# A change to a kernel

A Trainium2 kernel in raw Bass. Each change is traced through the code before it is run; then its result is given, and at the end why.

## The inputs

From the reference program:

~~~python
D_MODEL = 1024
BATCH = 1
SEQ = 512
DEPTH = 2
N_MIXERS = 2
N_CONV = (DEPTH + 1) // 2
N_ATTN = DEPTH // 2
CONV_WIDTH = 31
N_HEADS = 16
HEAD_DIM = D_MODEL // N_HEADS
BLOCK_Q = 128
PEER_HEADS = 8
PEER_DQ = 256
PEER_DQH = PEER_DQ // 2
N_KEYS = 128
N_EXPERTS = N_KEYS * N_KEYS
PEER_TOPK = 16
PEER_CHUNK = 128
ADA_CHUNKS = 6
EPS = 1e-6
kernel_name = 'hybrid_conv_stickbreak_peer_adaln'
_drawn_inputs = setup_inputs
def setup_inputs(seed: int = 0) -> dict:
    key = jax.random.key(seed)
    ks = jax.random.split(key, 24)
    D = D_MODEL
    n = jax.random.normal
    f = jnp.float32
    inv = D ** -0.5
    return {
        'x': n(ks[0], (BATCH, SEQ, D), f),
        'c': n(ks[1], (BATCH, D), f),
        'ada_w': n(ks[2], (DEPTH, D, ADA_CHUNKS * D), f) * (0.5 * inv),
        'ada_b': n(ks[3], (DEPTH, ADA_CHUNKS * D), f) * 0.01,
        'norm_mix_g': 1.0 + 0.02 * n(ks[4], (DEPTH, D), f),
        'norm_ffn_g': 1.0 + 0.02 * n(ks[5], (DEPTH, D), f),
        'cv_w_in': n(ks[6], (N_CONV, D, 2 * D), f) * inv,
        'cv_b_in': n(ks[7], (N_CONV, 2 * D), f) * 0.01,
        'cv_w_dw': n(ks[8], (N_CONV, CONV_WIDTH, D), f) * CONV_WIDTH ** -0.5,
        'cv_b_dw': n(ks[9], (N_CONV, D), f) * 0.01,
        'cv_ln_g': 1.0 + 0.02 * n(ks[10], (N_CONV, D), f),
        'cv_ln_b': n(ks[11], (N_CONV, D), f) * 0.01,
        'cv_w_out': n(ks[12], (N_CONV, D, D), f) * inv,
        'cv_b_out': n(ks[13], (N_CONV, D), f) * 0.01,
        'sb_w_qkv': n(ks[14], (N_ATTN, D, 3 * N_HEADS * HEAD_DIM), f) * inv,
        'sb_w_o': n(ks[15], (N_ATTN, N_HEADS * HEAD_DIM, D), f) * (N_HEADS * HEAD_DIM) ** -0.5,
        'pk_w_q': n(ks[16], (DEPTH, D, PEER_HEADS * PEER_DQ), f) * inv,
        'pk_keys': n(ks[17], (DEPTH, PEER_HEADS, 2, N_KEYS, PEER_DQH), f) * PEER_DQH ** -0.5,
        'pk_u': n(ks[18], (DEPTH, N_EXPERTS, D), f) * inv,
        'pk_v': n(ks[19], (DEPTH, N_EXPERTS, D), f),
        'final_g': 1.0 + 0.02 * n(ks[20], (D,), f),
    }
def setup_inputs(seed=0):
    import zlib
    import numpy as np
    out = dict(_drawn_inputs(seed))
    spreads = {}
    factors = {'norm_mix_g': 2.736,
     'cv_b_in': 4.221,
     'cv_b_dw': 3.205,
     'cv_ln_g': 2.922,
     'cv_ln_b': 4.126,
     'cv_b_out': 3.014,
     'final_g': 2.939}
    for name, (base, spread) in spreads.items():
        noise = np.random.default_rng([zlib.crc32(name.encode()), seed]).standard_normal(out[name].shape)
        drawn = base * np.exp(spread * noise) if base else spread * noise
        out[name] = __import__('jax').numpy.asarray(drawn.astype(out[name].dtype))
    for name, factor in factors.items():
        out[name] = (out[name] * factor).astype(out[name].dtype)
    return out
~~~

## The kernel

This version passes the check below. Parts that the changes do not touch are left out, as marked.

~~~python
from contextlib import ExitStack, contextmanager
import concourse.bass as bass
from concourse import mybir
F32 = mybir.dt.float32
I32 = mybir.dt.int32
U32 = mybir.dt.uint32
U16 = mybir.dt.uint16
BF16 = mybir.dt.bfloat16
ALU = mybir.AluOpType
ACT = mybir.ActivationFunctionType
AX = mybir.AxisListType
P = 128
D = 1024
SEQ = 512
DEPTH = 2
KB = D // P
TILES = SEQ // P
HALF = 2 * P
WIDTH = 31
HEADS = 16
HD = D // HEADS
PAIRS = HEADS // 2
PH = 8
NK = 128
TOPK = 16
PICKS = PH * TOPK
# ... lines 27 to 31 left out
NC = 256
CHUNK = KB * NC
UR = 8
VR = 4
BATCH = 8
BATCHES = PICKS // BATCH
ROUNDS = 2
ROUND = NK // ROUNDS
GROUP = 8
GROUPS = HALF // GROUP
SPARE = 2
QUAD = 4
PER_BATCH = NK // (2 * BATCHES)
# ... lines 45 to 52 left out
STRIP = 32
STRIPS = P // STRIP
# ... lines 55 to 60 left out
CHAIN = ([("glu", 0, h, i) for h in range(2) for i in range(8)] +
# ... lines 62 to 75 left out
OF_ADA = {_a: _n for _n, _a in enumerate(ADA)}
SH1, SC1, G1, SH2, SC2, G2 = range(0, ADA_CHUNKS, D // NC)
class Steps:
    def __init__(self, engine, sem, met):
        self.engine, self.sem, self.met, self.count, self.static = engine, sem, met, 0, 0
    def apart(self):
        self.engine.sem_inc(self.met, 1)
    def __call__(self, instruction):
        instruction.then_inc(self.sem, 1)
        self.count = self.count + 1
        self.static += 1
        self.engine.wait_ge(self.sem, self.count)
    def behind(self, instruction):
        instruction.then_inc(self.sem, 1)
        self.engine.wait_ge(self.sem, self.count)
        self.count = self.count + 1
        self.static += 1
    def free(self, instruction):
        instruction.then_inc(self.sem, 1)
        self.count = self.count + 1
        self.static += 1
# ... lines 97 to 106 stand in the diff
assert GROUP * ROUND <= 512 and BATCHES % 2 == 0 and SPARE * QUAD == GROUP and QUAD * ROUND == HALF
def build(nc, a, out):
    with ExitStack() as ctx:
        def sb(name, shape, dt=F32):
            return ctx.enter_context(nc.sbuf_tensor(name, shape, dt))
        def ps(name):
            return ctx.enter_context(nc.psum_tensor(name, [P, 512], F32))
        def sem(name):
            return ctx.enter_context(nc.semaphore(name))
        x = sb("x", [P, TILES, D])
        mod_rows = sb("mod_rows", [P, 3 * D])
        g1_row = mod_rows[:, 0:D]
        g2_row = sb("g2_row", [P, D])
        u_rows = sb("u_rows", [P, UR, D])
        v_rows = sb("v_rows", [P, VR, D])
# ... lines 122 to 125 left out
        region = sb("region", [P, (SPARE + ROUND) * HALF])
# ... lines 127 to 132 left out
        ident = sb("ident", [P, P])
# ... lines 134 to 142 left out
        iota_keys = sb("iota_keys", [P, NK])
# ... lines 144 to 158 left out
        gate_max = sb("gate_max", [P, 2, 2, PH])
        gate_sum = sb("gate_sum", [P, 2, 2, PH])
        gate_inv = sb("gate_inv", [P, 2, 2, PH])
        xn = scratch[:, 0:D]
        qs = scratch[:, D:2 * D].rearrange("p (s n) -> p s n", s=2)
        y_tmps = scratch[:, 2 * D:3 * D].rearrange("p (c n) -> p c n", c=2)
        y_tmp = scratch[:, 2 * D + 512:3 * D]
        hot2 = scratch[:, 0:2 * GROUP * NK].rearrange("p (s t n) -> p s t n", s=2, t=GROUP)
        hot1 = scratch[:, 2 * GROUP * NK:2 * GROUP * (NK + ROUND)].rearrange("p (s t n) -> p s t n", s=2, t=GROUP)
# ... lines 168 to 173 stand in the diff
               [u_rows[:, i:i + 2, :].rearrange("p r n -> p (r n)") for i in range(0, UR, 2)] + ada_slots)
        sub_keys = u_rows[:, 0:2, :].rearrange("p r n -> p (r n)")
        scores = [u_rows[:, 2:6, :].rearrange("p r n -> p (r n)").rearrange("p (t n) -> p t n", t=2),
                  v_rows[:, 0:4, :].rearrange("p r n -> p (r n)").rearrange("p (t n) -> p t n", t=2)]
        h_w = u_rows[:, 6:8, :].rearrange("p r n -> p (r n)").rearrange("p (k t) -> p k t", k=KB)
        columns_of = [h_t, h_w]
        keys_t = region[:, 0:4096].rearrange("p (k t) -> p k t", k=KB)
        values = region[:, 4096:8192].rearrange("p (t n) -> p t n", t=TILES)
        q_t = region[:, 8192:10240].rearrange("p (k t) -> p k t", k=KB)
        room = [[region[:, 10240 + i * 2048:10240 + (i + 1) * 2048] for i in range(3)],
                [r.rearrange("p r n -> p (r n)") for r in (u_rows[:, 2:4, :], v_rows[:, 0:2, :], u_rows[:, 4:6, :])]]
        beta_of, stay_of = ([r[i].rearrange("p (e t n) -> p e t n", e=2, t=2) for r in room] for i in (0, 2))
        a_t_of = [r[1].rearrange("p (e j q) -> p e j q", e=2, q=HALF) for r in room]
        PAST = WIDTH - 1
        LONG = PAST + SEQ
        u_t = region[:, 0:KB * LONG].rearrange("p (k t) -> p k t", k=KB)
        c_ts = [region[:, 4336 + i * 2048:6384 + i * 2048].rearrange("p (k t) -> p k t", k=KB) for i in range(2)]
        ln_rstd = region[:, 8432:8688]
        b_out_row = region[0:1, 8704:9728]
        c_sq = region[:, 12800:14848].rearrange("p (k t) -> p k t", k=KB)
        final_row = region[:, 0:1024]
        rank_room = [region[:, 10240:12288], u_rows[:, 2:4, :].rearrange("p r n -> p (r n)")]
        chosen_of = [r[:, 1024:1536].bitcast(BF16).rearrange("p (k n) -> p k n", k=TOPK) for r in rank_room]
        gates_0 = region[:, SPARE * HALF:].rearrange("p (i t) -> p i t", t=HALF)
        gates_1 = region[:, 0:ROUND * HALF].rearrange("p (q i r) -> p q i r", i=ROUND, r=QUAD)
        out_e = [ps(f"out_e{i}") for i in range(4)]
        acc = [ps("acc0"), ps("acc1")]
        mid = [ps("mid0"), ps("mid1")]
        turned = [acc[0], acc[1], mid[1]]
        UNITS = 2 * HEADS
        AFTER = FIRST
        PROJECTED = ((0, 1), (2,), (3, 4), (5,), (6, 7), (8,), (), ())
        def keys_seen(tt):
# ... lines 207 to 212 stand in the diff
            return cols[:, at:at + size] if i is None else cols[:, i + at:i + at + n]
        cols_in, b_out_in, final_in, keys_in = map(sem, ("cols_in", "b_out_in", "final_in", "keys_in"))
        x_in = [sem(f"x_in{h}") for h in range(2)]
        consts_ready = sem("consts_ready")
        weights_in = [sem(f"weights_in{i}") for i in range(2)]
        bias_in = sem("bias_in")
        now_in = [sem(f"now_in{i}") for i in range(NOW)]
        now_used = sem("now_used")
        ada_in = [sem(f"ada_in{i}") for i in range(2)]
        late_in = [sem(f"late_in{i}") for i in range(2)]
        late_used = sem("late_used")
        spare_in = [sem(f"spare_in{i}") for i in range(SPARES)]
        acc_full, acc_free, ada_used = sem("acc_full"), sem("acc_free"), sem("ada_used")
        c_silu_ready, c_pad_ready, strips_ready, ada_full, ada_ready, cols_full, rows_full, mod_ready, rows_ready, back_full = map(
            sem, ("c_silu_ready", "c_pad_ready", "strips_ready", "ada_full", "ada_ready", "cols_full", "rows_full", "mod_ready",
                  "rows_ready", "back_full"))
        root_ready, rstd_ready, xn_ready, xn_t_full, h_t_ready, h_rows_ready = map(
            sem, ("root_ready", "rstd_ready", "xn_ready", "xn_t_full", "h_t_ready", "h_rows_ready"))
        conv_ready, mean_full, centred, squared, var_full, dev_ready, normed, silu_ready = map(
            sem, ("conv_ready", "mean_full", "centred", "squared", "var_full", "dev_ready", "normed", "silu_ready"))
        scores_full, scores_ready = map(sem, ("scores_full", "scores_ready"))
# ... lines 234 to 239 stand in the diff
        u_in = [sem(f"u_in{i}") for i in range(UR)]
        v_in = [sem(f"v_in{i}") for i in range(VR)]
        u_used, v_used = sem("u_used"), sem("v_used")
        dots_ready, gelu_ready, acts_ready, x_dense, x_gather = map(
            sem, ("dots_ready", "gelu_ready", "acts_ready", "x_dense", "x_gather"))
        utab_in = [sem(f"utab_in{i}") for i in range(2)]
        vtab_in = [sem(f"vtab_in{i}") for i in range(2)]
        picks_t_full, picks_t_ready, hots_ready, hots_marked, hots_weighed, gates_full, gates_ready = map(
            sem, ("picks_t_full", "picks_t_ready", "hots_ready", "hots_marked", "hots_weighed", "gates_full", "gates_ready"))
        e_dots_full, e_gelu_ready, e_act_ready, vtab_used = map(
            sem, ("e_dots_full", "e_gelu_ready", "e_act_ready", "vtab_used"))
        act_steps, dve_steps, pool_steps = sem("act_steps"), sem("dve_steps"), sem("pool_steps")
        pool_waits_met, dve_waits_met = sem("pool_waits_met"), sem("dve_waits_met")
        last_root_ready, out_ready, stored = sem("last_root_ready"), sem("out_ready"), sem("stored")
        LAST = (2, 3, 0, 1)
        CREDIT = 2
        U_CREDIT, V_CREDIT = BATCH, BATCH
        def full(stage, l, h, i):
            return NUMBER[stage, l, h, i] + 1
        def free(stage, l, h, i):
            return CREDIT + NUMBER[stage, l, h, i] + 1
        def half_no(l, h):
            return 2 * l + h
        def norm_no(l, h, which, tt):
            return ((l * 2 + which) * 2 + (1 - h if l and not which else h)) * 2 + tt
        def normed_rows(h, which, tt):
            return h_rows[:, tt, :] if which and h else xn
        N_NORMS = 4 * 2 * DEPTH
# ... lines 268 to 273 stand in the diff
        def _(sp):
            sp.dma_start(cols[:, :], a["cols"]).then_inc(cols_in, 16)
            src = {("ada", 0): a["ada0"], ("ada", 1): a["ada1"], ("glu", 0): a["w_in"], ("out", 0): a["w_out"],
                   ("pk", 0): a["pk0"], ("qkv", 1): a["w_qkv"], ("out", 1): a["w_o"], ("pk", 1): a["pk1"]}
            def load(n):
                stage, l, h, i = CHAIN[n]
                if (stage, l, h) == ("qkv", 1, 1) and i in AHEAD:
                    sp.wait_ge(vtab_used, l * NK - 1 + n % 2)
                elif n >= 2:
# ... lines 283 to 285 left out
                sp.dma_start(weights[:, n % 2, :], src[stage, l][i, :, :]).then_inc(weights_in[n % 2], 16)
            def load_ada(l, i):
                n = OF_ADA[l, i]
                sp.wait_ge(*((ada_used, n - 1) if n >= 2 else (now_used, NOW)))
                sp.dma_start(ada_slots[n % 2], src["ada", l][i, :, :]).then_inc(ada_in[n % 2], 16)
# ... lines 291 to 297 left out
            def tables(l):
# ... lines 299 to 301 left out
                def v_in_(i, s):
                    sp.dma_start(weights[:, s, D:2 * D], a["pk_v"][bass.ds((i + l * NK) * NK, NK), :]).then_inc(vtab_in[s], 16)
# ... lines 304 to 332 left out
            for n in range(len(CHAIN)):
# ... lines 334 to 336 left out
                at = CHAIN[n]
# ... lines 338 to 345 left out
                if at[:3] == ("pk", 0, 1) and at[3] < SPARES:
                    sp.dma_start(spare_slots[at[3]], a["ada1"][ADA_CHUNKS - LATE - SPARES + at[3], :, :]).then_inc(spare_in[at[3]], 16)
# ... lines 348 to 354 left out
            sp.wait_ge(e_act_ready, DEPTH * NK)
# ... lines 356 to 361 left out
        def _(pool):
            steps = Steps(pool, pool_steps, pool_waits_met)
            steps(nc.gpsimd.memset(ident[:, :], 0.0))
            steps(nc.gpsimd.affine_select(out=ident[:, :], in_=ident[:, :], compare_op=ALU.not_equal, fill=1.0,
                                          base=0, pattern=[[-1, P]], channel_multiplier=1))
            steps(nc.gpsimd.memset(keep_past[:, :], 1.0))
            steps(nc.gpsimd.affine_select(out=keep_past[:, :], in_=keep_past[:, :], compare_op=ALU.is_gt, fill=0.0,
                                          base=0, pattern=[[-1, P]], channel_multiplier=1))
            steps(nc.gpsimd.memset(not_past[:, :], 0.0))
            steps(nc.gpsimd.affine_select(out=not_past[:, :], in_=not_past[:, :], compare_op=ALU.is_gt, fill=1.0,
                                          base=0, pattern=[[-1, P]], channel_multiplier=1))
# ... lines 373 to 378 left out
            def stage_indices(q, b, par, dst):
                steps(nc.gpsimd.tensor_copy(idx_now[:, dst, par, :], pick_idx[:, q % 2, bass.ds(b * BATCH, BATCH)]))
            def u_row(q, b, par, r):
                pool.wait_ge(u_used, (b + q * BATCHES) * BATCH + (r + 1 + U_CREDIT - UR))
                steps.apart()
                nc.gpsimd.indirect_dma_start(u_rows[:, r, :], None, a["pk_u"], bass.IndirectOffsetOnAxis(
                    ap=idx_now[:, 0, par, r:r + 1], axis=0)).then_inc(u_in[r], 16)
            def v_row(q, b, par, r):
                pool.wait_ge(v_used, (b + q * BATCHES) * BATCH + (r + 1 + V_CREDIT - VR))
                steps.apart()
                nc.gpsimd.indirect_dma_start(v_rows[:, r % VR, :], None, a["pk_v"], bass.IndirectOffsetOnAxis(
                    ap=idx_now[:, 1, par, r:r + 1], axis=0)).then_inc(v_in[r % VR], 16)
            def indices(q, b, par, dst):
                pool.wait_ge(*((u_used, (b + q * BATCHES) * BATCH + (1 + U_CREDIT - BATCH)) if dst == 0 else
# ... lines 393 to 399 stand in the diff
                for r in range(BATCH):
# ... lines 401 to 406 stand in the diff
                nc.gpsimd.iota(iota_places, pattern=[[1, TOPK], [0, 4 * TOPK]], base=0, channel_multiplier=0,
                               allow_small_or_imprecise_dtypes=True).then_inc(iota_ready, 1)
            def look_up(l, h, head):
                number = PK[l, h] + head
                tt_op, ts_op, copy = nc.gpsimd.tensor_tensor, nc.gpsimd.tensor_scalar, nc.gpsimd.tensor_copy
                chosen = chosen_of[h]
                here = slice(head * TOPK, (head + 1) * TOPK)
                pool.wait_ge(found, number + 1)
                steps(copy(top_f[:, :, :, :], top_i[:, number % 3]))
                for tc in range(4):
                    lists = chosen[:, :, tc * TOPK:(tc + 1) * TOPK]
                    steps.free(tt_op(lists, lists, top_f[:, tc // 2, tc % 2, :].unsqueeze(2).to_broadcast([P, TOPK, TOPK]), ALU.mult))
                steps.settle()
# ... lines 420 to 431 left out
            def mask_past(pair):
                for e in range(2):
                    for tt in range(2):
                        pool.wait_ge(sigs_ready, UNITS + 4 * pair + 2 * e + tt + 1)
                        n = keys_seen(tt)
                        for rows, fill in ((stay_of, 1.0), (beta_of, 0.0)):
                            own = rows[pair % 2][:, e, tt, n - P:n]
                            last = nc.gpsimd.affine_select(out=own, in_=own, compare_op=ALU.is_gt, fill=fill, base=0,
                                                           pattern=[[-1, P]], channel_multiplier=1)
                        last.then_inc(masked, 1)
            for q in range(2 * DEPTH):
                if q % 2 == 0:
                    l = q // 2
                    number_places(l)
                    for h in range(2):
                        for head in range(PH):
                            if (l, h, head) == (1, 0, AFTER):
# ... lines 449 to 459 stand in the diff
                both(q, BATCHES - 1, 1, (q + 1, 0) if q % 2 == 0 else None)
        @block.tensor
        def _(pe):
            pe.sem_inc(acc_free, CREDIT)
            pe.sem_inc(scores_ready, CREDIT)
            pe.sem_inc(gates_ready, CREDIT)
            pe.sem_inc(gates_full, CREDIT)
            pe.wait_ge(consts_ready, 1)
            def chunk_in(stage, l, h, i):
# ... lines 469 to 471 left out
                return weights[:, n % 2, :], acc[m % 2]
# ... lines 473 to 512 left out
            def ada_chunk(n, chunk, to, first):
                window = STRIP - 1 - n
                for k in range(KB):
                    at = k % STRIPS * STRIP
# ... lines 517 to 520 left out
            def beside(stage, l, h, i):
                for layer, n in BESIDE.get((stage, l, h, i), ()):
                    at = OF_ADA[layer, n]
                    pe.wait_ge(ada_in[at % 2], 16 * (at // 2 + 1))
                    ada_chunk(n, ada_slots[at % 2], out_e[1 - layer], n == (0 if layer else NOW)).then_inc(ada_used, 1)
# ... lines 526 to 571 left out
            def score(l, h, i, bank=None):
                n = i + PK[l, h]
                to = mid[i % 2] if bank is None else bank
                pe.wait_ge(acc_free, free("pk", l, h, i))
                pe.wait_ge(scores_ready, n + 1)
                for tt in range(2):
                    for c in range(2):
                        at = tt * 2 * NK + c * NK
                        last = nc.tensor.matmul(to[:, at:at + NK], qs[:, i % 2, c * HALF + tt * P:c * HALF + (tt + 1) * P],
                                                sub_keys[:, i * (2 * NK) + c * NK:i * (2 * NK) + (c + 1) * NK], start=True, stop=True)
                last.then_inc(scores_full, 1)
# ... lines 583 to 610 left out
            def first_attention():
                def logits(pair):
                    if pair % 2 == 0:
                        pe.wait_ge(acc_free, free("qkv", 1, 0, 4 + pair // 2))
# ... lines 615 to 633 left out
                def pair_out(pair):
                    if pair % 2 == 0:
                        pe.wait_ge(acc_free, free("qkv", 1, 0, 8 + pair // 2))
# ... lines 637 to 658 left out
            def second_attention():
                pe.wait_ge(acc_free, free("qkv", 1, 1, QKV[-1]))
# ... lines 661 to 706 left out
            def peer(l):
                pe.wait_ge(scores_ready, PK[l, 1] + PH + CREDIT)
                pe.wait_ge(looked_up, PK[l, 0] + PH)
                pe.wait_ge(picks_ready, 4 * l + 2)
                pe.wait_ge(ada_ready, 3)
                pe.wait_ge(h_rows_ready, 2 * l + 2)
# ... lines 713 to 739 stand in the diff
                                                start=True, stop=True)
                    last.then_inc(gates_full, 1)
                def u_block(pair, s):
                    pe.wait_ge(utab_in[s], pair * 16 + (dense_no(l, 0) // 2 + 1) * 16)
                    n = pair * 2 + (dense_no(l, 0) + s)
                    if type(n) is not int or n >= 2:
                        pe.wait_ge(e_gelu_ready, n - 1)
                    for k in range(KB):
                        last = nc.tensor.matmul(acc[s][:, 0:HALF], weights[:, s, k * P:(k + 1) * P], h_t[:, k, :],
                                                start=k == 0, stop=k == KB - 1)
                    last.then_inc(e_dots_full, 1)
                def v_block(pair, s, stop=False):
                    pe.wait_ge(vtab_in[s], pair * 16 + (dense_no(l, 0) // 2 + 1) * 16)
                    pe.wait_ge(e_act_ready, pair * 2 + (dense_no(l, 0) + s + 1))
                    for tt in range(2):
                        for c in range(2):
                            last = nc.tensor.matmul(out_e[2 * tt + c][:, :], e_act[:, s, tt * P:(tt + 1) * P],
# ... lines 757 to 765 stand in the diff
                    for n in range(2):
                        u_block(i * 2 + n, 1)
                        gates_group(i + GROUPS // 2, n)
                        v_block(i * 2 + n, 0)
                        u_block(i * 2 + (n + 1), 0)
                        v_block(i * 2 + n, 1)
                with pe.Fori((ROUNDS - 1) * ROUND // 2, NK // 2 - 1) as pair:
# ... lines 773 to 775 left out
                u_block(NK // 2 - 1, 1)
                v_block(NK // 2 - 1, 0)
                v_block(NK // 2 - 1, 1, True)
            pe.wait_ge(c_pad_ready, 1)
            for i in range(NOW):
                pe.wait_ge(now_in[i], 16)
                ada_chunk(i, now[i], out_e[0], i == 0).then_inc(now_used, 1)
# ... lines 783 to 825 left out
            for n in range(LATE):
                pe.wait_ge(late_in[n % 2], 16 * (n // 2 + 1))
                ada_chunk(ADA_CHUNKS - LATE + n, weights[:, n % 2, :], out_e[0], False).then_inc(late_used, 1)
# ... lines 829 to 856 left out
        def _(act):
# ... lines 858 to 861 left out
            def roots(h, t, ready=lambda tt: None):
# ... lines 863 to 865 left out
                nc.scalar.activation(root[:, h, :], sumsq[:, h, :], ACT.Sqrt, scale=1.0 / D, bias=eps_col[:, :]).then_inc(root_ready, 1)
            def scaled(h, which, tt):
                nc.scalar.activation(normed_rows(h, which, tt), x[:, 2 * h + tt, :], ACT.Copy, scale=rstd[:, h, tt:tt + 1]).then_inc(xn_ready, 1)
            def squares(l, h, which):
                if which:
                    act.wait_ge(acc_free, free("out", l, h, 3))
# ... lines 872 to 907 left out
            def glu(h, i):
                m = NUMBER["glu", 0, h, i]
                act.wait_ge(acc_full, full("glu", 0, h, i))
# ... lines 911 to 927 left out
            def take(h, j, kind):
                i = kind * 4 + j
                m = NUMBER["qkv", 1, h, i]
                act.wait_ge(acc_full, full("qkv", 1, h, i))
# ... lines 932 to 934 left out
                nc.scalar.activation(to, two, ACT.Copy).then_inc(acc_free, 1)
            def first_attention():
                def sigmoids(pair):
                    for e in range(2):
                        for tt in range(2):
                            n = (tt + 1) * P
                            act.wait_ge(z_full, 4 * pair + 3 + e)
                            for to, sign in ((stay_of, -1), (beta_of, 1)):
                                last = nc.scalar.activation(to[pair % 2][:, e, tt, 0:n], out_e[2 * e][:, tt * P:tt * P + n], ACT.Sigmoid,
                                                            scale=sign * HD ** -0.5)
# ... lines 945 to 953 left out
                def pair_out(pair):
                    act.wait_ge(o_full, pair + 1)
                    nc.scalar.activation(q_t[:, pair, :], mid[pair % 2][:, 0:HALF], ACT.Copy).then_inc(o_ready, 1)
# ... lines 957 to 967 left out
            def second_attention():
                def sigmoids(pair):
                    for e in range(2):
                        for tt in range(2):
                            n = keys_seen(tt)
                            act.wait_ge(z_full, UNITS + 4 * pair + 2 * tt + e + 1)
                            for to, sign in ((stay_of, -1), (beta_of, 1)):
                                last = nc.scalar.activation(to[pair % 2][:, e, tt, 0:n], out_e[2 * e + tt][:, 0:n], ACT.Sigmoid,
                                                            scale=sign * HD ** -0.5)
# ... lines 977 to 985 left out
                def pair_out(pair):
                    act.wait_ge(o_full, PAIRS + pair + 1)
                    nc.scalar.activation(q_t[:, pair, :], mid[0][:, 0:HALF], ACT.Copy).then_inc(o_ready, 1)
                act.wait_ge(looked_up, PK[1, 0] + FIRST)
# ... lines 990 to 997 left out
            def take_q(l, h, i):
                act.wait_ge(acc_full, full("pk", l, h, i))
                nc.scalar.activation(qs[:, i % 2, :], acc[NUMBER["pk", l, h, i] % 2][:, :], ACT.Copy).then_inc(acc_free, 1)
            def take_scores(l, h, i, bank=None):
                act.wait_ge(scores_full, PK[l, h] + i + 1)
# ... lines 1003 to 1005 left out
            def select(l, h, heads=range(PH), between={}):
                for i in heads:
# ... lines 1008 to 1012 left out
                    if i in between:
                        between[i]()
                if not (l and h):
                    take_scores(l, h, heads[-1])
            def take_back(l, tt):
                act.wait_ge(back_full, 2 * l + tt + 1)
                for c in range(2):
                    last = nc.scalar.activation(h_rows[:, tt, c * 512:(c + 1) * 512], out_e[2 + c][:, :], ACT.Copy)
# ... lines 1021 to 1023 left out
                    j = 2 * half_no(l, h) + tt
                    act.wait_ge(best_ready, j + 1)
                    nc.scalar.activation(pick_gate[:, h, tt, :], pick_gate[:, h, tt, :], ACT.Exp).then_inc(exp_ready, 1)
            def row_gelu(q, b):
                act.wait_ge(dots_ready, b + (q * BATCHES + 1))
                at = bass.ds(b * BATCH, BATCH)
# ... lines 1030 to 1044 stand in the diff
                        act.wait_ge(e_act_ready, i * 4 + (dense_no(l, 0) + 2 * s + 1))
# ... lines 1046 to 1066 stand in the diff
                    def blocks(b):
                        for n in range(PER_BATCH):
                            act.wait_ge(e_dots_full, b * PER_BATCH + (dense_no(l, g) + n + 1))
                            nc.scalar.activation(e_act[:, n % 2, :], acc[n % 2][:, 0:HALF], ACT.Gelu).then_inc(e_gelu_ready, 1)
                            if g == 0 and n % 2:
                                take_gates(1, b, n // 2)
                    with act.Fori(0, BATCHES - 1) as b:
                        blocks(b)
                        row_gelu(q, b + 1)
                    blocks(BATCHES - 1)
                    if g == 0:
                        row_gelu(q + 1, 0)
            def ada(part):
                act.wait_ge(ada_full, part + 1)
                nc.scalar.activation(ada_rows[:, :], out_e[part % 2][:, 0:NC], ACT.Copy).then_inc(ada_ready, 1)
# ... lines 1082 to 1148 left out
        def _(dve):
            steps = Steps(dve, dve_steps, dve_waits_met)
            tt_op, ts_op = nc.vector.tensor_tensor, nc.vector.tensor_scalar
# ... lines 1152 to 1168 left out
            def residual(l, h, i):
                m = NUMBER["out", l, h, i]
                dve.wait_ge(acc_full, full("out", l, h, i))
                dve.wait_ge(acc_free, free("out", l, h, i) - 1)
                at = slice(i * NC, (i + 1) * NC)
                both = y_tmp[:, :].rearrange("p (t n) -> p t n", t=2)
# ... lines 1175 to 1177 left out
                tt_op(to, to, both, ALU.add).then_inc(acc_free, 1)
                dve.wait_ge(acc_free, free("out", l, h, i))
            def conv(h, i, taps):
                if taps[0] == 0:
                    for k in (2 * i, 2 * i + 1):
                        dve.wait_ge(acc_free, free("glu", 0, h, k))
# ... lines 1184 to 1197 left out
            wide = [P, KB // 2, HALF]
# ... lines 1199 to 1209 left out
            def attention(h):
                def head_weights(head, par, e):
                    keys = [(2 * h + tt + 1) * P for tt in range(2)]
                    stay, beta = stay_of[par], beta_of[par]
                    for tt, n in enumerate(keys):
# ... lines 1215 to 1217 left out
                        dve.wait_ge(sigs_ready, head * 2 + (tt + 1))
                        own = slice(n - P, n)
# ... lines 1220 to 1225 left out
                    for tt, n in enumerate(keys):
                        if tt:
                            steps.settle()
                        tt_op(beta[:, e, tt, 0:n - 1], beta[:, e, tt, 0:n - 1], stay[:, e, tt, 1:n], ALU.mult).then_inc(a_ready, 1)
# ... lines 1230 to 1242 left out
            def choose(h, number):
                if number:
                    dve.wait_ge(looked_up, number)
                if number % (2 * PH) == 0:
                    dve.wait_ge(iota_ready, number // (2 * PH) + 1)
                steps.behind(tt_op(chosen_of[h], place_i[:, :, :, :].rearrange("p t c i -> p (t c i)").unsqueeze(1)
                                   .to_broadcast([P, TOPK, 4 * TOPK]), iota_places, ALU.is_equal))
            def rank(l, h, head, between=None, marked=False):
# ... lines 1251 to 1261 left out
                def list_(tt, c):
                    at = head * (2 * NK) + c * NK
# ... lines 1264 to 1269 left out
                dve.wait_ge(scores_ready, number + 1 + CREDIT)
# ... lines 1271 to 1325 left out
            def u_dot(q, b, r):
                dve.wait_ge(u_in[r], (b + q * BATCHES) * 16 + 16)
                stt_op(out=u_rows[:, r, :], in0=u_rows[:, r, :], scalar=1.0, in1=h_rows[:, q % 2, :], op0=ALU.mult, op1=ALU.mult,
                       accum_out=dots[:, bass.ds(b * BATCH + r, 1)]).then_inc(u_used, 1)
            def dots_done(q, b):
                dve.wait_ge(u_used, (b + q * BATCHES) * BATCH + (BATCH + U_CREDIT))
                dve.sem_inc(dots_ready, 1)
            def weigh(q, b):
                dve.wait_ge(gelu_ready, b + (q * BATCHES + 1))
                at = bass.ds(b * BATCH, BATCH)
                tt_op(acts[:, at], acts[:, at], pick_gate[:, 1, q % 2, at], ALU.mult).then_inc(acts_ready, 1)
                dve.wait_ge(acts_ready, b + (q * BATCHES + 1))
            def v_add(q, b, r):
                n = (b + q * BATCHES) * BATCH + r
                dve.wait_ge(v_in[r % VR], (b + q * BATCHES) * (16 * BATCH // VR) + 16 * (r // VR + 1))
                dve.wait_ge(v_used, n + V_CREDIT)
                stt_op(out=y[:, :], in0=v_rows[:, r % VR, :], scalar=acts[:, bass.ds(b * BATCH + r, 1)], in1=y[:, :],
                       op0=ALU.mult, op1=ALU.add).then_inc(v_used, 1)
            def add_gather(g, c):
                half = slice(c * 512, (c + 1) * 512)
# ... lines 1346 to 1352 stand in the diff
                    wide = [P, GROUP, ROUND]
                    full = [P, GROUP, NK]
                    steps.free(tt_op(hot1[:, s, :, :], iota_keys[:, ROUND:2 * ROUND].unsqueeze(1).to_broadcast(wide),
                                     pick_t[:, 0, tokens].unsqueeze(2).to_broadcast(wide), ALU.is_equal))
                    steps.behind(tt_op(hot2[:, s, :, :], iota_keys[:, :].unsqueeze(1).to_broadcast(full),
# ... lines 1358 to 1384 stand in the diff
                    steps(nc.vector.memset(y[:, :], 0.0))
                    dve.wait_ge(gates_ready, (l * ROUNDS + g + 1) * GROUPS + CREDIT)
                    def four(b, after):
                        weigh(q, b)
                        for n in range(PER_BATCH):
                            e_now = e_act[:, n % 2, :]
                            if g == 0:
                                gate = region[:, bass.ds(b * (PER_BATCH * HALF) + (SPARE + n) * HALF, HALF)]
                            else:
                                gate = gates_1[:, :, bass.ds(b * PER_BATCH + n, 1), :]
                                e_now = e_now.rearrange("p (q r) -> p q r", r=QUAD).unsqueeze(2)
                            dve.wait_ge(e_gelu_ready, b * PER_BATCH + (dense_no(l, g) + n + 1))
                            tt_op(e_now, e_now, gate, ALU.mult).then_inc(e_act_ready, 1)
# ... lines 1398 to 1409 left out
                    dve.wait_ge(gates_full, (l + 1) * ROUNDS * GROUPS + CREDIT)
# ... lines 1411 to 1413 left out
            def add_dense(l, tt):
                dve.wait_ge(vtab_used, (l + 1) * NK)
                for c in range(2):
                    steps.behind(tt_op(y_tmps[:, c, :], out_e[2 * tt + c][:, :], g2_row[:, c * 512:(c + 1) * 512], ALU.mult))
                for c in range(2):
                    half = slice(c * 512, (c + 1) * 512)
# ... lines 1420 to 1424 left out
            nc.vector.tensor_copy(c_pad[:, :, STRIP - 1:STRIP], c_act[:, :].unsqueeze(2)).then_inc(c_pad_ready, 1)
# ... lines 1426 to 1549 left out
~~~

## The check

Each version is built for the chip and then run in the instruction-level simulator with its race detector on. The run must end, and the outputs must be finite and agree with the reference within bounds. A version can fail by a data race, a semaphore race, a deadlock, NaN or inf, wrong values, a read of memory that it has not written, or a refusal by the build. The simulator fills memory that was never written with NaN and refuses most reads of bytes that still belong to an earlier tile.

## Change 1, to the kernel above

~~~diff
--- before.py
+++ after.py
@@ -97,10 +97,10 @@
     def settle(self):
         self.engine.wait_ge(self.sem, self.count)
     @contextmanager
-    def loop(self, times, per):
+    def loop(self, times, per, start=0):
         base, static = self.count, self.static
-        with self.engine.Fori(0, times) as i:
-            self.count = i * per + base
+        with self.engine.Fori(start, start + times) as i:
+            self.count = i * per + (base - start * per)
             yield i
             assert self.static - static == per, (self.static - static, per)
         self.count, self.static = base + times * per, static + times * per
@@ -168,6 +168,8 @@
         y = mod_rows[:, 0:D]
         pick_t = mod_rows[:, D:D + 3 * HALF].rearrange("p (m t) -> p m t", m=3)
         e_act = mod_rows[:, 2 * D:2 * D + 2 * HALF].rearrange("p (s t) -> p s t", s=2)
+        pool_hot2 = mod_rows[:, 2 * D:3 * D].rearrange("p (t n) -> p t n", t=GROUP)
+        pool_hot1 = region[:, 0:GROUP * ROUND].rearrange("p (t n) -> p t n", t=GROUP)
         ada_slots = [v_rows[:, i:i + 2, :].rearrange("p r n -> p (r n)") for i in range(0, VR, 2)]
         spare_slots = [region[:, at:at + CHUNK] for at in (0, 2048, 4336, 6384, 12800, 14848)]
         now = ([weights[:, i, :] for i in range(2)] +
@@ -207,6 +209,7 @@
             return (2 + tt + 1) * P
         first_banks = [mid, [acc[1], out_e[3]]]
         first_turned = [out_e[2:4], acc]
+        turned_picks = [out_e[0][:, 0:HALF], out_e[0][:, HALF:2 * HALF], acc[0][:, HALF:2 * HALF]]
         mean, var = out_e[1][:, 0:HALF], out_e[2][:, 0:HALF]
         def col(name, i=None, n=1):
             at, size = COLS[name]
@@ -234,6 +237,7 @@
         found, looked_up, best_ready, exp_ready, picks_ready = map(
             sem, ("found", "looked_up", "best_ready", "exp_ready", "picks_ready"))
         masked = sem("masked")
+        pool_hots_ready = sem("pool_hots_ready")
         iota_ready = sem("iota_ready")
         z_full, sigs_ready, a_ready, a_t_full, a_t_ready, o_full, o_ready = map(
             sem, ("z_full", "sigs_ready", "a_ready", "a_t_full", "a_t_ready", "o_full", "o_ready"))
@@ -268,6 +272,15 @@
         PK = {(l, h): half_no(l, h) * 8 for l in range(DEPTH) for h in range(2)}
         quarters = [slice(0, KB // 2), slice(KB // 2, KB)]
         block = ctx.enter_context(nc.Block())
+        FOURTH = 4
+        ITERS = GROUPS // FOURTH
+        OWN = GROUPS - ITERS
+        def own_no(n):
+            return n // FOURTH * (FOURTH - 1) + n % FOURTH
+        def group_of(m):
+            return m // (FOURTH - 1) * FOURTH + m % (FOURTH - 1)
+        def by_pool(n):
+            return n % FOURTH == FOURTH - 1
         def dense_no(l, g, i=0):
             return (l * ROUNDS + g) * ROUND + i
         @block.sync
@@ -393,7 +406,7 @@
                                (v_used, (b + q * BATCHES) * BATCH + (1 + V_CREDIT - BATCH))))
                 steps.apart()
                 stage_indices(q, b, par, dst)
-            def both(q, b, par, after):
+            def both(q, b, par, after, between={}):
                 indices(q, b, par, 1)
                 if after:
                     indices(*after, 1 - par, 0)
@@ -401,6 +414,23 @@
                     if after:
                         u_row(*after, 1 - par, r)
                     v_row(q, b, par, r)
+                    if r in between:
+                        between[r]()
+            def fourth_hots(l, j):
+                n = j * FOURTH + FOURTH - 1
+                if j:
+                    pool.wait_ge(gates_full, l * ROUNDS * GROUPS + CREDIT + n - FOURTH + 1)
+                else:
+                    pool.wait_ge(picks_t_ready, l + 1)
+                tokens = slice(n * GROUP, (n + 1) * GROUP)
+                wide, full = [P, GROUP, ROUND], [P, GROUP, NK]
+                steps.free(nc.gpsimd.tensor_tensor(pool_hot1, iota_keys[:, 0:ROUND].unsqueeze(1).to_broadcast(wide),
+                                                   pick_t[:, 0, tokens].unsqueeze(2).to_broadcast(wide), ALU.is_equal))
+                steps.behind(nc.gpsimd.tensor_tensor(pool_hot2, iota_keys[:, :].unsqueeze(1).to_broadcast(full),
+                                                     pick_t[:, 1, tokens].unsqueeze(2).to_broadcast(full), ALU.is_equal))
+                nc.gpsimd.tensor_tensor(pool_hot1, pool_hot1, pick_t[:, 2, tokens].unsqueeze(2).to_broadcast(wide), ALU.mult
+                                        ).then_inc(pool_hots_ready, 1)
+                steps.settle()
             def number_places(l):
                 if l:
                     pool.wait_ge(v_used, 2 * l * PICKS + V_CREDIT)
@@ -449,11 +479,22 @@
                                 for pair in range(PAIRS):
                                     mask_past(pair)
                             look_up(l, h, head)
-                    pool.wait_ge(scores_full, PK[l, 1] + 8)
-                    indices(q, 0, 0, 0) if q else stage_indices(q, 0, 0, 0)
-                    for r in range(BATCH):
+                            if h and head == PH - 3:
+                                pool.wait_ge(scores_full, PK[l, 1] + PH)
+                                indices(q, 0, 0, 0) if q else stage_indices(q, 0, 0, 0)
+                                u_row(q, 0, 0, 0)
+                            elif h and head == PH - 2:
+                                u_row(q, 0, 0, 1)
+                    fourth_hots(l, 0)
+                    for r in (2, 3, 4):
                         u_row(q, 0, 0, r)
-                with steps.loop(BATCHES // 2 - 1, 4) as i:
+                    fourth_hots(l, 1)
+                    for r in (5, 6, 7):
+                        u_row(q, 0, 0, r)
+                    fourth_hots(l, 2)
+                    both(q, 0, 0, (q, 1), {r: lambda j=3 + r: fourth_hots(l, j) for r in range(ITERS - 3)})
+                    both(q, 1, 1, (q, 2))
+                with steps.loop(BATCHES // 2 - 1 - (q % 2 == 0), 4, int(q % 2 == 0)) as i:
                     for par in range(2):
                         both(q, i * 2 + par, par, (q, i * 2 + (par + 1)))
                 both(q, BATCHES - 2, 0, (q, BATCHES - 1))
@@ -713,27 +754,30 @@
                 for m in range(3):
                     for tt in range(2):
                         src = pick_key[:, tt, m, :] if m < 2 else pick_gate[:, 0, tt, :]
-                        at = m * HALF + tt * P
-                        last = nc.tensor.transpose(mid[at // 512][:, at % 512:at % 512 + P], src, ident[:, :])
+                        last = nc.tensor.transpose(turned_picks[m][:, tt * P:(tt + 1) * P], src, ident[:, :])
                 last.then_inc(picks_t_full, 1)
                 def clear(c):
                     nc.tensor.matmul(out_e[c][:, :], zero_row[0:1, :], zero_row[0:1, 0:1].to_broadcast([1, 512]), start=True, stop=False)
-                for c in range(3):
+                for c in range(1, 3):
                     clear(c)
-                pe.wait_ge(picks_t_ready, l + 1)
-                def first_gates(i, s):
-                    n = i * 2 + (l * ROUNDS * GROUPS + s)
-                    pe.wait_ge(hots_ready, n + 1)
-                    pe.wait_ge(hots_weighed, i * 2 + (l * GROUPS + s + 1))
-                    pe.wait_ge(gates_ready, n + 1)
+                def first_gates(n):
+                    m = own_no(n)
+                    if by_pool(n):
+                        pe.wait_ge(pool_hots_ready, l * ITERS + n // FOURTH + 1)
+                        ones, twos = pool_hot1, pool_hot2
+                    else:
+                        pe.wait_ge(hots_ready, l * (OWN + GROUPS) + m + 1)
+                        pe.wait_ge(hots_weighed, l * OWN + m + 1)
+                        ones, twos = hot1[:, m % 2], hot2[:, m % 2]
+                    pe.wait_ge(gates_ready, l * ROUNDS * GROUPS + n + 1)
                     for t in range(GROUP):
                         first = t if t < GROUP // 2 else t - 1
-                        last = nc.tensor.matmul(first_banks[s][t // 4][:, t % 4 * NK:(t % 4 + 1) * NK], hot2[:, s, t, :],
-                                                hot1[:, s, first:first + 2, :].rearrange("p t n -> p (t n)"), start=True, stop=True)
+                        last = nc.tensor.matmul(first_banks[n % 2][t // 4][:, t % 4 * NK:(t % 4 + 1) * NK], twos[:, t, :],
+                                                ones[:, first:first + 2, :].rearrange("p t n -> p (t n)"), start=True, stop=True)
                     last.then_inc(gates_full, 1)
                 def gates_group(i, s):
                     n = i * 2 + (l * ROUNDS * GROUPS + s)
-                    pe.wait_ge(hots_ready, n + 1)
+                    pe.wait_ge(hots_ready, i * 2 + (l * ROUNDS * GROUPS + s + 1 - (l + 1) * ITERS))
                     pe.wait_ge(gates_ready, n + 1)
                     for t in range(GROUP):
                         last = nc.tensor.matmul(mid[s][:, t * ROUND:(t + 1) * ROUND], hot2[:, s, t, :], hot1[:, s, t, :],
@@ -757,9 +801,10 @@
                                                     weights[:, s, D + c * 512:D + (c + 1) * 512], start=False, stop=stop)
                     last.then_inc(vtab_used, 1)
                 u_block(0, 0)
-                with pe.Fori(0, GROUPS // 2) as i:
-                    for s in range(2):
-                        first_gates(i, s)
+                for n in range(GROUPS):
+                    first_gates(n)
+                pe.wait_ge(picks_t_ready, l + 1)
+                clear(0)
                 pe.wait_ge(gates_ready, (l * ROUNDS + 1) * GROUPS + CREDIT)
                 clear(3)
                 with pe.Fori(0, ROUND // 4) as i:
@@ -1030,15 +1075,15 @@
                 nc.scalar.activation(acts[:, at], dots[:, at], ACT.Gelu).then_inc(gelu_ready, 1)
             def peer(l):
                 act.wait_ge(picks_t_full, l + 1)
-                nc.scalar.activation(pick_t[:, 0:2, :].rearrange("p m t -> p (m t)"), mid[0][:, :], ACT.Copy)
-                nc.scalar.activation(pick_t[:, 2, :], mid[1][:, 0:HALF], ACT.Copy).then_inc(picks_t_ready, 1)
+                nc.scalar.activation(pick_t[:, 2, :], turned_picks[2], ACT.Copy)
+                nc.scalar.activation(pick_t[:, 0:2, :].rearrange("p m t -> p (m t)"), out_e[0][:, :], ACT.Copy).then_inc(picks_t_ready, 1)
                 exps(l, 1)
                 def take_gates(g, i, s):
                     act.wait_ge(gates_full, i * 2 + ((l * ROUNDS + g) * GROUPS + s + 1 + CREDIT))
                     if g == 0:
                         for c, bank in enumerate(first_banks[s]):
                             last = nc.scalar.activation(
-                                gates_0[:, :, bass.ds(i * (2 * GROUP) + s * GROUP + c * (GROUP // 2), GROUP // 2)],
+                                gates_0[:, :, (2 * i + s) * GROUP + c * (GROUP // 2):(2 * i + s) * GROUP + (c + 1) * (GROUP // 2)],
                                 bank[:, :].rearrange("p (t i) -> p i t", i=NK)[:, c * ROUND:(c + 1) * ROUND, :], ACT.Copy)
                         last.then_inc(gates_ready, 1)
                     else:
@@ -1046,21 +1091,20 @@
                         nc.scalar.activation(gates_1[:, bass.ds(i * (2 * SPARE) + s * SPARE, SPARE), :, :],
                                              mid[s][:, :].rearrange("p (q r i) -> p q i r", q=SPARE, r=QUAD), ACT.Copy
                                              ).then_inc(gates_ready, 1)
-                def weigh_hots(i, s):
-                    act.wait_ge(hots_marked, i * 2 + (l * GROUPS + s + 1))
+                def weigh_hots(m):
+                    act.wait_ge(hots_marked, l * OWN + m + 1)
                     for t in range(GROUP // 2, GROUP):
-                        last = nc.scalar.activation(hot1[:, s, t, :], hot1[:, s, t, :], ACT.Copy,
-                                                    scale=pick_t[:, 2, bass.ds(i * (2 * GROUP) + (s * GROUP + t), 1)])
+                        token = group_of(m) * GROUP + t
+                        last = nc.scalar.activation(hot1[:, m % 2, t, :], hot1[:, m % 2, t, :], ACT.Copy,
+                                                    scale=pick_t[:, 2, token:token + 1])
                     last.then_inc(hots_weighed, 1)
                 act.wait_ge(picks_t_ready, l + 1)
-                for s in range(2):
-                    weigh_hots(0, s)
-                with act.Fori(0, GROUPS // 2 - 1) as i:
-                    for s in range(2):
-                        take_gates(0, i, s)
-                        weigh_hots(i + 1, s)
-                for s in range(2):
-                    take_gates(0, GROUPS // 2 - 1, s)
+                for m in range(2):
+                    weigh_hots(m)
+                for n in range(GROUPS):
+                    take_gates(0, n // 2, n % 2)
+                    if not by_pool(n) and own_no(n) + 2 < OWN:
+                        weigh_hots(own_no(n) + 2)
                 row_gelu(2 * l, 0)
                 for g in range(ROUNDS):
                     q = 2 * l + g
@@ -1346,7 +1390,7 @@
                 steps(tt_op(y_tmp[:, :], y[:, half], g2_row[:, half], ALU.mult))
                 steps(tt_op(x[:, 2 + g, half], x[:, 2 + g, half], y_tmp[:, :], ALU.add))
             def peer(l):
-                dve.wait_ge(picks_t_ready, l + 1)
+                dve.wait_ge(picks_t_full, l + 1)
                 def hots(i, s):
                     dve.wait_ge(gates_full, i * 2 + ((l * ROUNDS + 1) * GROUPS + s + 1))
                     tokens = bass.ds(i * (2 * GROUP) + s * GROUP, GROUP)
@@ -1358,27 +1402,27 @@
                                        pick_t[:, 1, tokens].unsqueeze(2).to_broadcast(full), ALU.is_equal))
                     tt_op(hot1[:, s, :, :], hot1[:, s, :, :], pick_t[:, 2, tokens].unsqueeze(2).to_broadcast(wide), ALU.mult
                           ).then_inc(hots_ready, 1)
-                def first_hots(i, s):
-                    dve.wait_ge(gates_full, i * 2 + (l * ROUNDS * GROUPS + s + 1))
-                    tokens = bass.ds(i * (2 * GROUP) + s * GROUP, GROUP)
-                    own = bass.ds(i * (2 * GROUP) + s * GROUP, GROUP // 2)
+                def first_hots(m):
+                    n, s = group_of(m), m % 2
+                    dve.wait_ge(gates_full, l * ROUNDS * GROUPS + (n + 1 if m < 2 else group_of(m - 2) + 1 + CREDIT))
+                    tokens = slice(n * GROUP, (n + 1) * GROUP)
+                    own = slice(n * GROUP, n * GROUP + GROUP // 2)
                     wide, full, half = [P, GROUP, ROUND], [P, GROUP, NK], [P, GROUP // 2, ROUND]
                     tt_op(hot1[:, s, :, :], iota_keys[:, 0:ROUND].unsqueeze(1).to_broadcast(wide),
-                          pick_t[:, 0, tokens].unsqueeze(2).to_broadcast(wide), ALU.is_equal).then_inc(hots_marked, 1)
+                          turned_picks[0][:, tokens].unsqueeze(2).to_broadcast(wide), ALU.is_equal).then_inc(hots_marked, 1)
                     tt_op(hot2[:, s, :, :], iota_keys[:, :].unsqueeze(1).to_broadcast(full),
-                          pick_t[:, 1, tokens].unsqueeze(2).to_broadcast(full), ALU.is_equal)
-                    dve.wait_ge(hots_marked, i * 2 + (l * GROUPS + s + 1))
+                          turned_picks[1][:, tokens].unsqueeze(2).to_broadcast(full), ALU.is_equal)
+                    dve.wait_ge(hots_marked, l * OWN + m + 1)
                     mine = hot1[:, s, 0:GROUP // 2, :]
-                    tt_op(mine, mine, pick_t[:, 2, own].unsqueeze(2).to_broadcast(half), ALU.mult).then_inc(hots_ready, 1)
+                    tt_op(mine, mine, turned_picks[2][:, own].unsqueeze(2).to_broadcast(half), ALU.mult).then_inc(hots_ready, 1)
                 dve.wait_ge(h_rows_ready, 2 * l + 2)
-                pairs = GROUPS // 2 // BATCH
-                for r in range(BATCH):
-                    with dve.Fori(r * pairs, (r + 1) * pairs) as i:
-                        for s in range(2):
-                            first_hots(i, s)
-                    if r == 0:
+                for j in range(ITERS):
+                    for m in range(j * (FOURTH - 1), (j + 1) * (FOURTH - 1)):
+                        first_hots(m)
+                    if j == 0:
                         softmax(l, 1)
-                    u_dot(2 * l, 0, r)
+                    u_dot(2 * l, 0, j)
+                dve.wait_ge(picks_t_ready, l + 1)
                 dots_done(2 * l, 0)
                 for g in range(ROUNDS):
                     q = 2 * l + g
~~~

### Trace

1. Hunks in order.
   - `loop` gains `start`.
   - New views: `pool_hot2` (mod_rows 2048:3072), `pool_hot1` (region 0:512), and `turned_picks` (out_e[0] whole, acc[0] 256:512). New semaphore: `pool_hots_ready`.
   - Constants: GROUPS = 256/8 = 32, FOURTH = 4, ITERS = 8, OWN = 24.
   - `both` takes `between`, and Pool gets `fourth_hots`. Pool's first row gathers move earlier and batches 0 and 1 are peeled.
   - PE: transposes go to new banks, `first_gates` is unrolled, `clear(0)` is postponed, and the `gates_group` count changes.
   - ACT: copies come from the new banks, and `weigh_hots` runs on 24 groups.
   - DVE: `first_hots` reads PSUM directly, and `u_dot` comes once per three own groups.

2. Loop helper. For even q, start = 1 and times = 16//2 - 1 - 1 = 6, so i = 1..6. The count is `i * per + (base - start * per)`, which is base at i = 1. The indices i*2+par cover batches 2..13, while 0 and 1 are peeled and 14 and 15 are tailed. All batches are present once. For odd q it is the old loop.

3. Bytes of the new views. Does `pool_hot2` collide with `e_act` (mod_rows 2048:2560)? ACT writes `e_act` in `blocks`, after the loop `for n in range(GROUPS): take_gates(0, ...)`. That loop waits for group 31's matmuls, so PE is finished with `pool_hot2`. `pool_hot1` spans region 0:512, while `gates_0` starts at SPARE*HALF = 512. `gates_1` does cover 0:512, but it is filled later by the same ACT stream. Both views are disjoint in bytes or ordered.

4. Numbering. `own_no` of n = 0,1,2,4 is 0,1,2,3, and n = 30 gives 23. `group_of(3)` = 4 and `group_of(23)` = 30. A layer increments `hots_ready` 24 + 32 = 56 times, and `first_gates` waits on l*56 + m + 1. At i = 16, s = 0, `gates_group` waits for 32 + 64l + 1 - 8(l+1) = 56l + 25, which is the first second-round increment. Consistent.

5. Slot reuse on DVE. At m = 2, l = 0, `first_hots` waits for `gates_full` at group_of(0)+1+2 = 3. With CREDIT 2 preloaded, that means group 0 is done. At m = 23 it is group_of(21)+3 = 31, so group 28 is done, and m = 21 used slot 1. The later `hots(0, 0)` overwrites slot 0 (m = 22, group 29) after `gates_full` = 33, when groups 0..30 are done. That closes too.

6. Slot reuse on Pool. For j = 1, n = 7, the wait is `gates_full` >= 2 + 7 - 4 + 1 = 6, so groups 0..3 are done and group 3, the previous user of `pool_hot1`, is included. For j = 7, n = 31, it waits for 30, so group 27 is done. `steps.behind` settles the free op before the in-place multiply. The multiply's own completion is carried by `pool_hots_ready`, and the next write waits for PE, which waited on that. Ordered.

7. Early gathers. `u_row(q,0,0,0)` lands in u_rows row 0, part of `sub_keys`. Pool first waits for `scores_full` at PK[l,1] + 8, so all score matmuls of half 1 have read it. Rows 2 and 3 hold `chosen_of[1]`, but those rows are gathered only after every `look_up`. The index tile is staged after head 5, and it needs picks 0..7, which are head 0's. The lines storing `pick_idx` are left out.

8. Bank sharing. `turned_picks[2]` is acc[0] 256:512, and PE issues `u_block(0, 0)` into acc[0] 0:256 right after the transposes. For l = 0 that block waits on `utab_in` only. ACT reads acc[0] after `picks_t_full`, and DVE reads it up to m = 23. No printed wait separates these from the matmuls. The Trainium skill's PSUM page says a TensorE write and a ScalarE or VectorE read of one bank and quadrant collide even at disjoint columns. It says the same of ACT reading out_e[0] beside DVE. This is a real hazard, though it depends on timing, on left-out table-load waits, and on whether the detector works by bank.

9. Is Pool able to issue all eight `fourth_hots`? j = 0, 1, 2 come before `both`. Then `both(q, 0, 0, (q, 1), {r: lambda j=3 + r: ... for r in range(ITERS - 3)})` attaches j = 3..7 to r = 0..4. Inside `both`, `v_row(q, b, par, r)` precedes `if r in between: between[r]()`.

10. The waits in that loop for q = 0, b = 0:
    - `v_row` waits for `v_used` >= r + 1 + V_CREDIT - VR = r + 5, which is 5, 6, 7, 8 for r = 0..3.
    - `v_add` of n = 0 waits for V_CREDIT = 8 before its own increment, so the preload is 8.
    - r = 0..3 therefore pass, and j = 3..6 run.
    - The paired `u_row(q, 1, 1, r)` waits for `u_used` >= 8 + r + 1, thus for `u_dot` r. For r = 4 that follows own groups 12..14, reachable with j = 3 done.
    - r = 4 then waits in `v_row` for `v_used` >= 9, meaning the first `v_add` is complete. `fourth_hots(l, 7)` stands behind that wait.

11. Can that first `v_add` happen without j = 7? It multiplies by `acts`, which `weigh` finishes after `gelu_ready`. ACT's `row_gelu(2 * l, 0)` follows `take_gates` of n = 31. DVE's batch loop also stands behind `dve.wait_ge(gates_ready, (l * ROUNDS + g + 1) * GROUPS + CREDIT)`, 34 for l = 0. Both need PE's `first_gates(31)`. Because `by_pool(31)` holds, that waits for `pool_hots_ready` >= 0 + 31//4 + 1 = 8, but Pool has produced only j = 0..6, so 7.

12. The cycle is closed: Pool at `v_row` r = 4 waits on DVE, DVE waits on ACT's gates, ACT waits on PE's group 31, and PE waits on Pool's eighth hot. Could a left-out line move `v_add` earlier? ACT's printed order, gates first and `row_gelu` after, already keeps `acts` from being ready. The old code had no such edge because DVE built every first-round hot.

13. Remaining places. `clear(0)` now follows all `first_gates`, after DVE's last read is proven by `hots_ready`, and after `picks_t_ready` for ACT's copy. Accumulation into out_e[0] starts later, so the bytes there are safe.

14. Weighing. The bank sharing in step 8 may be reported earlier if the detector counts disjoint columns of one bank. The wait cycle of steps 10 to 12 depends on no timing and stops layer 0 on every schedule. The forecast is a hang, with Pool at `v_used` 9 and PE at `pool_hots_ready` 8.

Verdict before the run: it deadlocks (chance of passing: 6 in 100).

### Result

The version was refused by the build.

~~~text
AssertionError: tensor_tensor on nc.gpsimd: is_equal with in0 dt.float32, in1 dt.float32 and out dt.float32 has no Pool-engine datapath: with a floating-point out the Pool engine runs only pow, or add, subtract and mult on floating-point inputs (neuron-cc: NCC_IBIR766 "the Pool engine only supports pow/add/subtract/mult for float TensorTensor", or NCC_IXCG966 / NCC_IXCG083 when in0 is a 32- or 64-bit integer); use nc.vector.tensor_tensor
  line 1591, in kernel: build(nc, aps, out)
  line 374, in build: @block.gpsimd
  line 488, in _: fourth_hots(l, 0)
  line 427, in fourth_hots: steps.free(nc.gpsimd.tensor_tensor(pool_hot1, iota_keys[:, 0:ROUND].unsqueeze(1).to_broadcast(wide),
~~~

## Trying a fix

The build refuses the first `is_equal` in `fourth_hots`: a float32 `tensor_tensor` on `nc.gpsimd`, where only pow, add, subtract and mult run. The change set this off by copying DVE's comparisons to Pool; `pool_hot2` repeats it. Each token's key is one value per partition, so `tensor_scalar` can compare it with `iota_keys` and apply the weight as its second operation; Pool keeps its quarter.

Behind the refusal stand two faults that the trace found. In steps 10 to 12, `fourth_hots(l, 7)` sits after a `v_row` needing `v_used` 9; it must precede that gather. In step 8, `turned_picks[2]` shares `acc[0]` with `u_block(0, 0)`, and ACT and DVE read `out_e[0]` together. `out_e[1]` is free there if `clear(1)` is postponed like `clear(0)`; DVE must follow ACT's copies.

~~~diff
--- before.py
+++ after.py
@@ -210,5 +210,5 @@
         first_banks = [mid, [acc[1], out_e[3]]]
         first_turned = [out_e[2:4], acc]
-        turned_picks = [out_e[0][:, 0:HALF], out_e[0][:, HALF:2 * HALF], acc[0][:, HALF:2 * HALF]]
+        turned_picks = [out_e[0][:, 0:HALF], out_e[0][:, HALF:2 * HALF], out_e[1][:, 0:HALF]]
         mean, var = out_e[1][:, 0:HALF], out_e[2][:, 0:HALF]
         def col(name, i=None, n=1):
@@ -414,7 +414,7 @@
                     if after:
                         u_row(*after, 1 - par, r)
-                    v_row(q, b, par, r)
                     if r in between:
                         between[r]()
+                    v_row(q, b, par, r)
             def fourth_hots(l, j):
                 n = j * FOURTH + FOURTH - 1
@@ -423,13 +423,11 @@
                 else:
                     pool.wait_ge(picks_t_ready, l + 1)
-                tokens = slice(n * GROUP, (n + 1) * GROUP)
-                wide, full = [P, GROUP, ROUND], [P, GROUP, NK]
-                steps.free(nc.gpsimd.tensor_tensor(pool_hot1, iota_keys[:, 0:ROUND].unsqueeze(1).to_broadcast(wide),
-                                                   pick_t[:, 0, tokens].unsqueeze(2).to_broadcast(wide), ALU.is_equal))
-                steps.behind(nc.gpsimd.tensor_tensor(pool_hot2, iota_keys[:, :].unsqueeze(1).to_broadcast(full),
-                                                     pick_t[:, 1, tokens].unsqueeze(2).to_broadcast(full), ALU.is_equal))
-                nc.gpsimd.tensor_tensor(pool_hot1, pool_hot1, pick_t[:, 2, tokens].unsqueeze(2).to_broadcast(wide), ALU.mult
-                                        ).then_inc(pool_hots_ready, 1)
-                steps.settle()
+                for t in range(GROUP):
+                    token = slice(n * GROUP + t, n * GROUP + t + 1)
+                    nc.gpsimd.tensor_scalar(out=pool_hot2[:, t, :], in0=iota_keys[:, :], scalar1=pick_t[:, 1, token],
+                                            scalar2=None, op0=ALU.is_equal)
+                    last = nc.gpsimd.tensor_scalar(out=pool_hot1[:, t, :], in0=iota_keys[:, 0:ROUND], scalar1=pick_t[:, 0, token],
+                                                   scalar2=pick_t[:, 2, token], op0=ALU.is_equal, op1=ALU.mult)
+                last.then_inc(pool_hots_ready, 1)
             def number_places(l):
                 if l:
@@ -759,6 +757,5 @@
                 def clear(c):
                     nc.tensor.matmul(out_e[c][:, :], zero_row[0:1, :], zero_row[0:1, 0:1].to_broadcast([1, 512]), start=True, stop=False)
-                for c in range(1, 3):
-                    clear(c)
+                clear(2)
                 def first_gates(n):
                     m = own_no(n)
@@ -806,4 +803,5 @@
                 pe.wait_ge(picks_t_ready, l + 1)
                 clear(0)
+                clear(1)
                 pe.wait_ge(gates_ready, (l * ROUNDS + 1) * GROUPS + CREDIT)
                 clear(3)
@@ -1391,5 +1389,5 @@
                 steps(tt_op(x[:, 2 + g, half], x[:, 2 + g, half], y_tmp[:, :], ALU.add))
             def peer(l):
-                dve.wait_ge(picks_t_full, l + 1)
+                dve.wait_ge(picks_t_ready, l + 1)
                 def hots(i, s):
                     dve.wait_ge(gates_full, i * 2 + ((l * ROUNDS + 1) * GROUPS + s + 1))
~~~

Each Pool comparison now takes its key as a per-partition scalar, and the fused multiply leaves no in-place hazard. Group 31's hots precede the gather that needs `v_used` 9, so the wait cycle opens. Both turned banks are cleared only after their readers. The main risk is that the build also refuses `is_equal` in a Pool `tensor_scalar`; the earlier row gathers and left-out waits are a second one. A pass is more likely than not. Chance of passing: 66 in 100.

The patched version passed the check.

The run confirms that Pool's `tensor_scalar` form builds and that the whole patch ends with right values; it was not run on a chip. It cures the refusal. The wait cycle and bank edits were not tested alone, so this run does not show whether the version would have failed without either; `v_used` 9 is layer 0's number, and layer 1's is 265. The wait on `picks_t_ready` gives up the overlap of DVE's first hots with ACT's copies.

## Why change 1 failed

The build's message gives the deciding rule: with a floating-point out, a Pool `tensor_tensor` runs pow, or add, subtract and mult on floating-point inputs, and a comparison is outside that list. Before the change these comparisons stood in `first_hots` on DVE, where the same form is legal. The passing run shows that the limit does not extend to `is_equal` in Pool's `tensor_scalar`.

On a chip. The build refuses this version, so no program exists and nothing reaches a chip.

The trace in hindsight. Step 14's forecast of a hang, and with it the verdict, was wrong: the build refused the version first. Step 6 counted the slot reuse in `fourth_hots` correctly, but no step asked whether Pool can perform the operation. The printed lines gave a reason to ask: in `look_up`, Pool's `tt_op` on lists uses `ALU.mult`, while `choose` and `first_hots` leave `is_equal` to DVE. Step 7 also has a wrong detail: `chosen_of[1]` is 1024:1536 of rows 2 and 3, so it lies in row 3 alone; the order that the step gives still holds.

The wait cycle of steps 9 to 12 recounts correctly, but the refusal comes first, so it never ran. The patched version does not have it: in `both`, `between[r]()` now stands before `v_row`, so the eighth hot is issued before the wait of `v_row` at r = 4.

The two sharings of step 8 are gone as well: `turned_picks[2]` is in `out_e[1]`, and DVE waits on `picks_t_ready`, so ACT's copies end first. `clear(1)` stands beside `clear(0)`, after `first_gates` and PE's own wait on `picks_t_ready`. Whether the check would have reported those sharings was not run.

To carry over. When a change moves an operation from the Vector engine to the Pool engine, check the operation and operand dtypes against what Pool runs in that instruction form before tracing waits: a float32 `is_equal` is refused as `tensor_tensor` there, while the `tensor_scalar` form built.
